# A change to a kernel

A Trainium2 kernel in Tile. Each change is traced through the code before it is run; then its result is given, and at the end why.

## The inputs

From the reference program:

~~~python
D_MODEL = 1024
BATCH = 1
SEQ = 256
DEPTH = 1
HEAD_DIM = 64
N_GROUPS = 4
GROUP_WIDTH = D_MODEL // N_GROUPS
H_FOX = GROUP_WIDTH // HEAD_DIM
H_DIFF = GROUP_WIDTH // HEAD_DIM
DIFF_QK_DIM = HEAD_DIM // 2
H_DSA = GROUP_WIDTH // HEAD_DIM
H_IDX = 4
D_IDX = 64
K_SEL_MAX = 256
CONV_CH = GROUP_WIDTH
CONV_WIDTH = 31
Q_BLOCK = 128
NUM_BUCKETS = 32
MAX_DISTANCE = 128
N_BIAS_HEADS = H_DIFF + H_DSA
N_EXPERTS = 32
TOP_K = 4
D_FF = D_MODEL
SWIGLU_LIMIT = 7.0
SWIGLU_ALPHA = 1.702
FORGET_BIAS_INIT = 4.0
DEEPNORM_ALPHA = (2 * DEPTH) ** 0.25
DEEPNORM_BETA = (8 * DEPTH) ** -0.25
LN_EPS = 1e-5
IN_WIDTHS = (GROUP_WIDTH, GROUP_WIDTH, GROUP_WIDTH, H_FOX,
             GROUP_WIDTH, GROUP_WIDTH, GROUP_WIDTH,
             GROUP_WIDTH, GROUP_WIDTH, GROUP_WIDTH, H_IDX * D_IDX, D_IDX, H_IDX,
             2 * CONV_CH)
N_IN = sum(IN_WIDTHS)
SPLIT_POINTS = tuple(sum(IN_WIDTHS[:i + 1]) for i in range(len(IN_WIDTHS) - 1))
V_SLOTS = (2, 6, 9)
F_SLOT = 3
~~~

The reference program's inputs, by name, type and shape:

~~~text
x: float32 [1, 256, 1024]
rel_bias: float32 [32, 8]
w_in: float32 [1, 1024, 3144]
forget_b: float32 [1, 4]
diff_lambda: float32 [1, 4, 32]
diff_norm_g: float32 [1, 64]
conv_w: float32 [1, 31, 256]
conv_b: float32 [1, 256]
conv_ln_g: float32 [1, 256]
conv_ln_b: float32 [1, 256]
w_out: float32 [1, 1024, 1024]
ln1_g: float32 [1, 1024]
ln1_b: float32 [1, 1024]
router_w: float32 [1, 1024, 32]
router_b: float32 [1, 32]
w_gu: float32 [1, 32, 1024, 2048]
b_gu: float32 [1, 32, 2048]
w_down: float32 [1, 32, 1024, 1024]
b_down: float32 [1, 32, 1024]
ln2_g: float32 [1, 1024]
ln2_b: float32 [1, 1024]
~~~

## The kernel

This version passes the check below.

~~~python
import math
from contextlib import ExitStack
import numpy as np
import concourse.bass as bass
import concourse.tile as tile
from concourse import mybir
from concourse.bass import ds
import concourse._compat as _compat
def _warn_once_fixed(msg, *args, **kwargs):
    pass
_compat.warn_once_per_call_stack = _warn_once_fixed
_compat.log.warn_once_per_call_stack = _warn_once_fixed
try:
    bass.log.warn_once_per_call_stack = _warn_once_fixed
except Exception:
    pass
F32 = mybir.dt.float32
I32 = mybir.dt.int32
AF = mybir.ActivationFunctionType
OP = mybir.AluOpType
AX = mybir.AxisListType
PSUM = bass.MemoryType.PSUM
L, D, E, CAP, SLOTS = 256, 1024, 32, 64, 64
ALPHA = 2 ** 0.25
EPS = 1e-5
LAMBDA_INIT = 0.8 - 0.6 * math.exp(0.0)
NEG = -1e30
BIG = 3e38
RING = 6
SLOT = 4096
_W = (256, 256, 256, 4, 256, 256, 256, 256, 256, 256, 256, 64, 4, 512)
_N = ("fq", "fk", "fv", "ff", "dq", "dk", "dv", "sq", "sk", "sv", "iq", "ik", "iw", "cu")
_OFF = {n: (sum(_W[:i]), w) for i, (n, w) in enumerate(zip(_N, _W))}
CHUNKS = (("iq", "ik", "ik", "iw", "ff"), ("cu",), ("sq", "sk"), ("sv", "fv"), ("fq", "fk"), ("dq", "dk"), ("dv",))
CW = [sum(_OFF[n][1] for n in c) for c in CHUNKS]
_CONST = [("ident", 128), ("tri", 128), ("strict", 128), ("iota", 64), ("causal", 256), ("ones", 128)]
_PAR = [("fb", 4), ("rb", 32), ("lam", 128), ("dng", 64), ("cw", 62), ("cb", 2), ("clg", 2), ("clb", 2),
        ("g1", 8), ("b1", 8), ("rw", 256)]
PK = {}
_o = 0
for _n, _w in _CONST + _PAR:
    PK[_n] = (_o, _w)
    _o += _w
PKW = _o
def _buckets():
    n = np.arange(L)
    nf = np.maximum(n, 1).astype(np.float32)
    large = 16 + (np.log(nf / np.float32(16)) / np.float32(math.log(128 / 16)) * np.float32(16)).astype(np.int32)
    return np.where(n < 16, n, np.minimum(large, 31))
def layout(x, rel_bias, w_in, forget_b, diff_lambda, diff_norm_g, conv_w, conv_b, conv_ln_g, conv_ln_b,
           w_out, ln1_g, ln1_b, router_w, router_b, w_gu, b_gu, w_down, b_down, ln2_g, ln2_b):
    f = np.float32
    A = {}
    A["xt"] = np.ascontiguousarray(x[0].T.reshape(8, 128, L).transpose(1, 0, 2))
    A["xs"] = np.ascontiguousarray(x[0].reshape(2, 128, D).transpose(1, 0, 2))
    for i, c in enumerate(CHUNKS):
        w = np.concatenate([w_in[0][:, _OFF[n][0]:_OFF[n][0] + _OFF[n][1]] for n in c], axis=1)
        A[f"wi{i}"] = np.ascontiguousarray(w.reshape(8, 128, CW[i]).transpose(1, 0, 2)).reshape(128, 8 * CW[i])
    wo = w_out[0].reshape(8, 128, D).transpose(1, 0, 2)
    A["wo0"] = np.ascontiguousarray(wo[:, 4:8]).reshape(128, SLOT)
    A["wo1"] = np.ascontiguousarray(wo[:, 0:4]).reshape(128, SLOT)
    we = np.empty((E, 6, 128, SLOT), f)
    we[:, 0:4].reshape(E, 4, 128, 2, 2, D)[...] = (
        w_gu[0].reshape(E, 4, 2, 128, D, 2).transpose(0, 1, 3, 2, 5, 4))
    we[:, 4:6].reshape(E, 2, 128, 4, D)[...] = w_down[0].reshape(E, 2, 4, 128, D).transpose(0, 1, 3, 2, 4)
    A["we"] = we
    A["bg"] = np.ascontiguousarray(
        b_gu[0].reshape(E, 2, 512, 2).transpose(3, 1, 0, 2).reshape(128, 512))
    A["bd"] = np.concatenate([b_down[0], ln1_g, ln1_b, ln2_g, ln2_b], axis=0)
    i = np.arange(128)
    P = {}
    P["ident"] = (i[:, None] == i[None]).astype(f)
    P["tri"] = (i[:, None] <= i[None]).astype(f)
    P["strict"] = (i[:, None] < i[None]).astype(f)
    P["iota"] = np.broadcast_to(np.arange(1, 65, dtype=f), (128, 64))
    k = np.arange(L)
    P["causal"] = np.where(k[None] <= i[:, None] + 128, 0.0, NEG).astype(f)
    P["ones"] = np.ones((128, 128), f)
    P["fb"] = np.broadcast_to(forget_b, (128, 4))
    P["rb"] = np.broadcast_to(router_b, (128, 32))
    P["lam"] = np.broadcast_to(diff_lambda.reshape(1, 128), (128, 128))
    P["dng"] = np.broadcast_to(diff_norm_g, (128, 64))
    P["cw"] = conv_w[0].T.reshape(2, 128, 31).transpose(1, 0, 2).reshape(128, 62)
    for n, a in (("cb", conv_b), ("clg", conv_ln_g), ("clb", conv_ln_b)):
        P[n] = a[0].reshape(2, 128).T
    P["g1"] = ln1_g[0].reshape(8, 128).T
    P["b1"] = ln1_b[0].reshape(8, 128).T
    P["rw"] = router_w[0].reshape(8, 128, 32).transpose(1, 0, 2).reshape(128, 256)
    A["pk"] = np.ascontiguousarray(np.concatenate([np.asarray(P[n], f) for n, _ in _CONST + _PAR], axis=1))
    dist = i[:, None] + 128 - k[None]
    t5 = rel_bias[_buckets()[np.maximum(dist, 0)]]
    t5 = np.where((dist >= 0)[..., None], t5, f(NEG)).astype(f)
    A["t5"] = np.ascontiguousarray(t5.transpose(0, 2, 1))
    return A
def body(ctx, tc, nc, A, out, dbg=None, cap=CAP):
    pk_p = ctx.enter_context(tc.tile_pool(name="pk", bufs=1))
    ring = ctx.enter_context(tc.tile_pool(name="ring", bufs=RING))
    ps = ctx.enter_context(tc.tile_pool(name="ps", bufs=1, space=PSUM))
    ctx.enter_context(tc.manual_schedule())
    V, S, T, G = nc.vector, nc.scalar, nc.tensor, nc.gpsimd
    def dump(name, t):
        if dbg and name in dbg:
            nc.sync.dma_start(dbg[name], t)
    def bank(tag, shape, name=None):
        return ps.tile(shape, F32, name=name or tag, tag=tag)
    srcs = [(A[f"wi{i}"], 8 * CW[i]) for i in range(len(CHUNKS))] + [(A["wo0"], SLOT), (A["wo1"], SLOT)]
    srcs += [(A["we"][e, c], SLOT) for e in range(E) for c in range(6)]
    tiles = []
    def prefetch():
        n = len(tiles)
        if n < len(srcs):
            src, w = srcs[n]
            t = ring.tile([128, SLOT], F32, name="w", tag="w")
            nc.sync.dma_start(t[:, :w], src)
            tiles.append(t)
    pk = pk_p.tile([128, PKW], F32, name="pkt")
    def par(n, a=None):
        o, w = PK[n]
        return pk[:, o:o + w]
    ident = par("ident")
    z = pk_p.tile([128, 2, D], F32, name="z")
    bg = pk_p.tile([128, 512], F32, name="bg")
    bd = pk_p.tile([36, D], F32, name="bd")
    rwg = pk_p.tile([128, 8, 32], F32, name="rwg")
    R1 = pk_p.tile([128, 2, 32], F32, name="R1")
    gates = pk_p.tile([128, 2, 32], F32, name="gates")
    flag = pk_p.tile([1, 1], I32, name="flag")
    fe = ExitStack()
    fp = fe.enter_context(tc.tile_pool(name="fe", bufs=1))
    fw = fe.enter_context(tc.tile_pool(name="few", bufs=2))
    xt = fp.tile([128, 8, L], F32, name="xt", tag="xt")
    nc.scalar.dma_start(xt, A["xt"])
    prefetch()
    nc.scalar.dma_start(pk, A["pk"])
    for _ in range(RING - 1):
        prefetch()
    t5 = fp.tile([128, 8, L], F32, name="t5", tag="t5")
    nc.gpsimd.dma_start(t5, A["t5"])
    nc.gpsimd.dma_start(bg, A["bg"])
    nc.gpsimd.dma_start(bd, A["bd"])
    half = pk_p.tile([128, 4], F32, name="half")
    V.memset(half, -0.5)
    def rsqrt(t):
        G.tensor_tensor(t, t, half[:, :t.shape[1]], op=OP.pow)
    def wi(i):
        return tiles[i][:, :8 * CW[i]].rearrange("p (k n) -> p k n", k=8)
    nbank = [0]
    def mbank(shape, name):
        t = bank(f"m{nbank[0] % 4}", shape, name)
        nbank[0] += 1
        return t
    def projT(i, c0, nb, dst, scale=1.0, width=128):
        w = wi(i)
        p = mbank([128, nb, L], "pj")
        for b in range(nb):
            for k in range(8):
                T.matmul(p[:, b], w[:, k, c0 + b * 128:c0 + (b + 1) * 128], xt[:, k], start=k == 0, stop=k == 7)
        if dst is not None:
            S.activation(dst, p, AF.Copy, scale=scale)
        return p
    def projR(i, c0, n, dst):
        w = wi(i)
        for tb in range(2):
            p = mbank([128, n], "pr")
            for k in range(8):
                T.matmul(p, xt[:, k, tb * 128:(tb + 1) * 128], w[:, k, c0:c0 + n], start=k == 0, stop=k == 7)
            S.activation(dst[:, tb], p, AF.Copy)
    iq = fp.tile([128, 2, L], F32, name="iq", tag="iq")
    ik = fp.tile([128, 1, L], F32, name="ik")
    iwf = fp.tile([128, 2, 8], F32, name="iwf")
    projT(0, 0, 2, iq)
    projT(0, 256, 1, ik)
    projR(0, 384, 8, iwf)
    prefetch()
    selm = [None, fp.tile([128, L], F32, name="selm1")]
    selm[0] = fp.tile([128, 128], F32, name="selm0")
    iw16 = fp.tile([128, 2, 4], F32, name="iw16")
    V.tensor_scalar(iw16, iwf[:, :, 0:4], 1.0 / 16, None, op0=OP.mult)
    isc = {}
    for qb in (1, 0):
        kl = 128 * (qb + 1)
        R = fw.tile([128, 2, 2, L], F32, name="R", tag="s4")
        pp = [bank(f"r{2 * (1 - qb) + par_}", [128, 2, L], "is") for par_ in range(2)]
        for h in range(4):
            r = slice(64 * (h % 2), 64 * (h % 2) + 64)
            T.matmul(pp[h % 2][:, h // 2, :kl], iq[r, h // 2, qb * 128:qb * 128 + 128], ik[r, 0, :kl],
                     start=True, stop=True)
        for par_ in range(2):
            S.activation(R[:, par_, :, :kl], pp[par_][:, :, :kl], AF.Relu)
        sc = fp.tile([128, L], F32, name=f"isc{qb}")[:, :kl]
        mask = par("causal")[:, L - kl:]
        for h in range(4):
            V.scalar_tensor_tensor(sc, R[:, h % 2, h // 2, :kl], iw16[:, qb, h:h + 1], mask if h == 0 else sc,
                                   op0=OP.mult, op1=OP.add)
        isc[qb] = sc
    def topk(qb):
        sc = isc[qb]
        for r in range(8):
            m8 = fw.tile([128, 8], F32, name="m8", tag="m8")
            V.max(m8, sc)
            V.match_replace(sc, m8, sc, -BIG)
        V.tensor_scalar(selm[qb], sc, -2e38, NEG, op0=OP.is_gt, op1=OP.mult)
    topk(1)
    topk(0)
    dbias = [fp.tile([128, 4, 128], F32, name="dbias0"), fp.tile([128, 4, L], F32, name="dbias1")]
    for qb in (0, 1):
        kl = 128 * (qb + 1)
        for h in range(4):
            G.tensor_tensor(dbias[qb][:, h], t5[:, 4 + h, L - kl:], selm[qb], op=OP.add)
    cga = fp.tile([128, 2, 30 + L], F32, name="cga")
    V.memset(cga[:, :, :30], 0.0)
    pa = projT(1, 0, 2, None)
    pg = projT(1, 256, 2, None)
    sg = fw.tile([128, 2, L], F32, name="sg", tag="s2")
    S.activation(sg, pg, AF.Sigmoid)
    V.tensor_tensor(cga[:, :, 30:], pa, sg, op=OP.mult)
    prefetch()
    cv = fp.tile([128, 2, L], F32, name="cv")
    cw = par("cw").rearrange("p (b j) -> p b j", b=2)
    for b in range(2):
        V.tensor_scalar(cv[:, b], cga[:, b, 0:L], cw[:, b, 0:1], par("cb")[:, b:b + 1], op0=OP.mult, op1=OP.add)
        for j in range(1, 31):
            V.scalar_tensor_tensor(cv[:, b], cga[:, b, j:j + L], cw[:, b, j:j + 1], cv[:, b],
                                   op0=OP.mult, op1=OP.add)
    sq = fp.tile([128, 2, L], F32, name="sq", tag="sq")
    sk = fp.tile([128, 2, L], F32, name="sk", tag="sk")
    projT(2, 0, 2, sq, 0.125)
    projT(2, 256, 2, sk)
    prefetch()
    sfv = fp.tile([128, 2, 512], F32, name="sfv")
    projR(3, 0, 512, sfv)
    prefetch()
    yT = fp.tile([128, 8, L], F32, name="yT")
    mx = fp.tile([128, 4, 2, 4], F32, name="mx")
    sm = fp.tile([128, 4, 2, 4], F32, name="sm")
    def scores64(q, k, qb, extra=None):
        kl = 128 * (qb + 1)
        pp = [bank(f"r{a}", [128, 2, L], "sc") for a in range(2)]
        for h in range(4):
            r = slice(64 * (h % 2), 64 * (h % 2) + 64)
            T.matmul(pp[h % 2][:, h // 2, :kl], q[r, h // 2, qb * 128:qb * 128 + 128], k[r, h // 2, :kl],
                     start=True, stop=extra is None)
            if extra is not None:
                extra(pp[h % 2][:, h // 2, :kl], h, qb)
        return pp
    def softmax(gi, qb, srcs_, biases, nm):
        kl = 128 * (qb + 1)
        Pt = fw.tile([128, nm, L], F32, name="Pt", tag="Pt")
        m = mx[:, gi, qb]
        s = sm[:, gi, qb]
        for i in range(nm):
            V.tensor_tensor_reduce(Pt[:, i, :kl], srcs_[i], biases[i], 1.0, -BIG, OP.add, OP.max, m[:, i:i + 1])
        V.tensor_scalar(m, m, -1.0, None, op0=OP.mult)
        for i in range(nm):
            S.activation(Pt[:, i, :kl], Pt[:, i, :kl], AF.Exp, bias=m[:, i:i + 1], accum_out=s[:, i:i + 1])
        V.reciprocal(s, s)
        return Pt, s
    def transp(Pt, qb, PT):
        if qb == 0:
            p = bank("r2", [128, 4, 128], "tp")
            for h in range(4):
                T.transpose(p[:, h], Pt[:, h, :128], ident)
            S.activation(PT[:, :, 0], p, AF.Copy)
        else:
            for hp in range(2):
                p = bank(f"r{3 - hp}", [128, 2, 2, 128], "tp")
                for a in range(2):
                    for kb in range(2):
                        T.transpose(p[:, a, kb], Pt[:, 2 * hp + a, kb * 128:kb * 128 + 128], ident)
                S.activation(PT[:, 2 * hp:2 * hp + 2, 1:3], p, AF.Copy)
    def attn64(gi, q, k, v, v0, biasf, y0, extra=None):
        PT = fp.tile([128, 4, 3, 128], F32, name="PT", tag="PT")
        for qb in (1, 0):
            kl = 128 * (qb + 1)
            pp = scores64(q, k, qb, extra)
            Pt, s = softmax(gi, qb, [pp[h % 2][:, h // 2, :kl] for h in range(4)],
                            [biasf(h, qb) for h in range(4)], 4)
            for h in range(4):
                V.tensor_scalar(Pt[:, h, :kl], Pt[:, h, :kl], s[:, h:h + 1], None, op0=OP.mult)
            transp(Pt, qb, PT)
        py = bank("r2", [128, 2, L], "py")
        for h in range(4):
            r = slice(64 * (h % 2), 64 * (h % 2) + 64)
            c = v0 + 64 * h
            T.matmul(py[r, h // 2], v[:, 0, c:c + 64], PT[:, h, 0:2], start=True, stop=False)
            T.matmul(py[r, h // 2, 128:], v[:, 1, c:c + 64], PT[:, h, 2], start=False, stop=True)
        S.activation(yT[:, y0:y0 + 2], py, AF.Copy)
    attn64(2, sq, sk, sfv, 0, lambda h, qb: dbias[qb][:, h], 4)
    fq = fp.tile([128, 2, L], F32, name="fq", tag="iq")
    fk = fp.tile([128, 2, L], F32, name="fk")
    projT(4, 0, 2, fq, 0.125)
    projT(4, 256, 2, fk)
    prefetch()
    lf = fp.tile([128, 2, 4], F32, name="lf")
    nlf = fp.tile([128, 2, 4], F32, name="nlf")
    fb = par("fb")[:, None, :].to_broadcast([128, 2, 4])
    V.tensor_tensor(lf, iwf[:, :, 4:8], fb, op=OP.add)
    V.tensor_scalar(nlf, lf, -1.0, None, op0=OP.mult)
    V.tensor_tensor(lf, lf, nlf, op=OP.min)
    S.activation(lf, lf, AF.Exp)
    S.activation(lf, lf, AF.Ln, bias=1.0)
    V.scalar_tensor_tensor(nlf, nlf, 0.0, lf, op0=OP.max, op1=OP.add)
    tri = par("tri")
    triw = fp.tile([128, L], F32, name="triw")
    V.tensor_copy(triw[:, :128], tri)
    V.memset(triw[:, 128:], 1.0)
    def decay(o, h, qb):
        kl = 128 * (qb + 1)
        T.matmul(o, nlf[:, 0, h:h + 1].to_broadcast([128, 128]), triw[:, :kl], start=False, stop=qb == 0)
        if qb:
            T.matmul(o[:, 128:], nlf[:, 1, h:h + 1].to_broadcast([128, 128]), tri, start=False, stop=True)
    attn64(0, fq, fk, sfv, 256, lambda h, qb: par("causal")[:, L - 128 * (qb + 1):], 0, decay)
    dq = fp.tile([128, 2, L], F32, name="dq", tag="sq")
    dk = fp.tile([128, 2, L], F32, name="dk", tag="sk")
    dv = fp.tile([128, 2, 256], F32, name="dv")
    projT(5, 0, 2, dq, 32 ** -0.5)
    projT(5, 256, 2, dk)
    prefetch()
    projR(6, 0, 256, dv)
    prefetch()
    lt = fp.tile([128, 2, 32], F32, name="lt")
    lam4 = par("lam").rearrange("p (a b c) -> p a b c", a=2, b=2)
    V.tensor_tensor(lt, lam4[:, :, 0], lam4[:, :, 1], op=OP.mult)
    ls = fp.tile([128, 2], F32, name="ls")
    V.tensor_reduce(ls, lt, AX.X, OP.add)
    S.activation(ls, ls, AF.Exp)
    nlam = fp.tile([128, 1], F32, name="nlam")
    V.tensor_tensor(nlam, ls[:, 1:2], ls[:, 0:1], op=OP.subtract)
    V.tensor_scalar(nlam, nlam, -LAMBDA_INIT, None, op0=OP.add)
    dng = fp.tile([128, 64], F32, name="dng")
    V.tensor_scalar(dng, par("dng"), 1.0 - LAMBDA_INIT, None, op0=OP.mult)
    PT = fp.tile([128, 4, 3, 128], F32, name="PTd", tag="PT")
    for qb in (1, 0):
        kl = 128 * (qb + 1)
        pp = [bank(f"r{a}", [128, 2, L], "ds") for a in range(4)]
        for hp in range(2):
            for a in range(4):
                r = slice(32 * a, 32 * a + 32)
                T.matmul(pp[a][:, hp, :kl], dq[r, hp, qb * 128:qb * 128 + 128], dk[r, hp, :kl], start=True, stop=True)
        Pd = fw.tile([128, 4, L], F32, name="Pd", tag="s4")
        for hp in range(2):
            Pt, s = softmax(1 + 2 * hp, qb, [pp[a][:, hp, :kl] for a in range(4)],
                            [t5[:, 2 * hp + a // 2, L - kl:] for a in range(4)], 4)
            s2 = s.rearrange("p (h m) -> p h m", m=2)[:, :, 1]
            V.tensor_scalar(s2, s2, nlam, None, op0=OP.mult)
            for j in range(2):
                d = Pd[:, 2 * hp + j, :kl]
                V.tensor_scalar(d, Pt[:, 2 * j, :kl], s[:, 2 * j:2 * j + 1], None, op0=OP.mult)
                V.scalar_tensor_tensor(d, Pt[:, 2 * j + 1, :kl], s[:, 2 * j + 1:2 * j + 2], d, op0=OP.mult, op1=OP.add)
        transp(Pd, qb, PT)
        py = bank("r1", [128, 4, 64], "pyd")
        for h in range(4):
            for kb in range(qb + 1):
                T.matmul(py[:, h], PT[:, h, qb + kb], dv[:, kb, 64 * h:64 * h + 64], start=kb == 0, stop=kb == qb)
        yd = fw.tile([128, 4, 64], F32, name="yd", tag="s2")
        y2 = fw.tile([128, 4, 64], F32, name="y2", tag="s2")
        rs = fw.tile([128, 4], F32, name="rs", tag="rs")
        S.activation(yd, py, AF.Copy)
        V.tensor_tensor(y2, yd, yd, op=OP.mult)
        V.tensor_reduce(rs, y2, AX.X, OP.add)
        V.tensor_scalar(rs, rs, 1.0 / 64, EPS, op0=OP.mult, op1=OP.add)
        rsqrt(rs)
        V.tensor_tensor(yd, yd, rs[:, :, None].to_broadcast([128, 4, 64]), op=OP.mult)
        V.tensor_tensor(yd, yd, dng[:, None, :].to_broadcast([128, 4, 64]), op=OP.mult)
        p = bank("r0", [128, 2, 128], "tyd")
        for a in range(2):
            T.transpose(p[:, a], yd[:, 2 * a:2 * a + 2].rearrange("p a b -> p (a b)"), ident)
        S.activation(yT[:, 2:4, qb * 128:qb * 128 + 128], p, AF.Copy)
    pz = bank("r1", [128, 2, 2, 128], "pz")
    for tb in range(2):
        pc = bank(f"r{2 + tb}", [128, 2, 128], "pc")
        for b in range(2):
            T.transpose(pc[:, b], cv[:, b, tb * 128:tb * 128 + 128], ident)
        st = fw.tile([128, 6], F32, name="st", tag="st")
        mv = fw.tile([128, 2], F32, name="mv", tag="mv")
        V.bn_stats(st, pc.rearrange("p a b -> p (a b)"))
        V.bn_aggr(mv, st)
        V.tensor_scalar(mv[:, 1:2], mv[:, 1:2], EPS, None, op0=OP.add)
        rsqrt(mv[:, 1:2])
        cz = fw.tile([128, 2, 128], F32, name="cz", tag="cz")
        V.tensor_scalar(cz, pc, mv[:, 0:1], mv[:, 1:2], op0=OP.subtract, op1=OP.mult)
        for b in range(2):
            T.transpose(pz[:, b, tb], cz[:, b], ident)
    for b in range(2):
        cs = fw.tile([128, L], F32, name="cs", tag="s2")
        cl = fw.tile([128, L], F32, name="cl", tag="s2")
        src = pz[:, b].rearrange("p a b -> p (a b)")
        S.activation(cl, src, AF.Identity, bias=par("clb")[:, b:b + 1], scale=par("clg")[:, b:b + 1])
        S.activation(cs, src, AF.Sigmoid, bias=par("clb")[:, b:b + 1], scale=par("clg")[:, b:b + 1])
        V.tensor_tensor(yT[:, 6 + b], cl, cs, op=OP.mult)
    dump("yT", yT)
    xs = fp.tile([128, 2, D], F32, name="xs", tag="xt")
    nc.scalar.dma_start(xs, A["xs"])
    mix = [[bank(f"m{2 * tb + n}", [128, 512], "mix") for n in range(2)] for tb in range(2)]
    order = (4, 5, 6, 7, 0, 1, 2, 3)
    for tb in range(2):
        for i, k in enumerate(order):
            w = tiles[7 + i // 4].rearrange("p (k n) -> p k n", k=4)
            for n in range(2):
                T.matmul(mix[tb][n], yT[:, k, tb * 128:tb * 128 + 128], w[:, i % 4, n * 512:n * 512 + 512],
                         start=i == 0, stop=i == 7)
    prefetch()
    prefetch()
    V.tensor_tensor(rwg, par("rw").rearrange("p (k e) -> p k e", k=8),
                    par("g1")[:, :, None].to_broadcast([128, 8, 32]), op=OP.mult)
    def layernorm_stats(v, tb):
        st = fw2.tile([128, 2, 6], F32, name="lst", tag="lst")
        mv = fw2.tile([128, 2], F32, name="lmv", tag="lmv")
        for n in range(2):
            V.bn_stats(st[:, n], v[:, n * 512:n * 512 + 512])
        V.bn_aggr(mv, st)
        V.tensor_scalar(mv[:, 1:2], mv[:, 1:2], EPS, None, op0=OP.add)
        rsqrt(mv[:, 1:2])
        return mv
    fw2 = pk_p
    zT = fp.tile([128, 8, L], F32, name="zT", tag="t5")
    pl = [bank("r0", [128, 32], "pl0"), bank("r1", [128, 32], "pl1")]
    rw = par("rw").rearrange("p (k e) -> p k e", k=8)
    for tb in range(2):
        for k in range(8):
            T.matmul(pl[tb], par("b1")[:, k:k + 1].to_broadcast([128, 128]), rw[:, k], start=k == 0, stop=False)
    for tb in range(2):
        for n in range(2):
            V.scalar_tensor_tensor(z[:, tb, n * 512:n * 512 + 512], xs[:, tb, n * 512:n * 512 + 512], ALPHA,
                                   mix[tb][n], op0=OP.mult, op1=OP.add)
        mv = layernorm_stats(z[:, tb], tb)
        V.tensor_scalar(z[:, tb], z[:, tb], mv[:, 0:1], mv[:, 1:2], op0=OP.subtract, op1=OP.mult)
        for g in range(2):
            p = bank(f"r{2 + g}", [128, 4, 128], "zt")
            for a in range(4):
                k = 4 * g + a
                T.transpose(p[:, a], z[:, tb, k * 128:k * 128 + 128], ident)
            S.activation(zT[:, 4 * g:4 * g + 4, tb * 128:tb * 128 + 128], p, AF.Copy)
        for k in range(8):
            T.matmul(pl[tb], zT[:, k, tb * 128:tb * 128 + 128], rwg[:, k], start=False, stop=k == 7)
    lg = fp.tile([128, 2, 36], F32, name="lg")
    lr = fp.tile([128, 2, 36], F32, name="lr")
    m8 = fp.tile([128, 2, 8], F32, name="rm8")
    m4 = fp.tile([128, 2, 8], F32, name="rm4")
    sel = fp.tile([128, 2, 32], F32, name="sel")
    gs = fp.tile([128, 2], F32, name="gs")
    nm = fp.tile([128, 2], F32, name="nm")
    V.memset(lg[:, :, 32:], BIG)
    V.memset(m4[:, :, 4:], BIG)
    for tb in range(2):
        V.tensor_tensor(lg[:, tb, :32], pl[tb], par("rb"), op=OP.add)
        V.max(m8[:, tb], lg[:, tb, :32])
        V.tensor_copy(m4[:, tb, :4], m8[:, tb, :4])
        V.match_replace(lr[:, tb], m4[:, tb], lg[:, tb], -BIG)
        V.tensor_scalar(sel[:, tb], lr[:, tb, :32], -2e38, None, op0=OP.is_lt)
        V.tensor_scalar(nm[:, tb:tb + 1], m8[:, tb, 0:1], -1.0, None, op0=OP.mult)
        S.activation(gates[:, tb], lg[:, tb, :32], AF.Exp, bias=nm[:, tb:tb + 1])
    V.tensor_tensor(gates, gates, sel, op=OP.mult)
    V.tensor_reduce(gs, gates, AX.X, OP.add)
    V.reciprocal(gs, gs)
    V.tensor_tensor(gates, gates, gs[:, :, None].to_broadcast([128, 2, 32]), op=OP.mult)
    pr = [bank("r2", [128, 32], "pr0"), bank("r3", [128, 32], "pr1")]
    T.matmul(pr[0], par("strict"), sel[:, 0], start=True, stop=True)
    T.matmul(pr[1], par("ones"), sel[:, 0], start=True, stop=False)
    T.matmul(pr[1], par("strict"), sel[:, 1], start=False, stop=True)
    for tb in range(2):
        V.scalar_tensor_tensor(R1[:, tb], pr[tb], 1.0, sel[:, tb], op0=OP.add, op1=OP.mult)
    dump("z", z)
    dump("R1", R1)
    dump("gates", gates)
    fe.close()
    mo = ctx.enter_context(tc.tile_pool(name="mo", bufs=1))
    mw = ctx.enter_context(tc.tile_pool(name="mw", bufs=2))
    iota = par("iota")
    R1m = mo.tile([128, 2, 32], F32, name="R1m")
    if cap == CAP:
        R1m = R1
    else:
        V.scalar_tensor_tensor(R1m, R1, cap + 0.5, R1, op0=OP.is_lt, op1=OP.mult)
    fm = mo.tile([128, 1], F32, name="fm")
    V.tensor_reduce(fm, R1.rearrange("p a b -> p (a b)"), AX.X, OP.max)
    gT = mo.tile([32, L], F32, name="gT")
    acc = [[bank(f"m{2 * tb + n}", [128, 512], "acc") for n in range(2)] for tb in range(2)]
    def build_P(e0, ne):
        P = mw.tile([128, 2, 4, SLOTS], F32, name="P", tag="P")[:, :, :ne]
        PG = mw.tile([128, 2, 4, 2, SLOTS], F32, name="PG", tag="PG")[:, :, :ne]
        for tb in range(2):
            V.tensor_tensor(P[:, tb], iota[:, None, :].to_broadcast([128, ne, SLOTS]),
                            R1m[:, tb, e0:e0 + ne, None].to_broadcast([128, ne, SLOTS]), op=OP.is_equal)
        for tb in range(2):
            V.tensor_tensor(PG[:, tb], P[:, tb, :, None, :].to_broadcast([128, ne, 2, SLOTS]),
                            gates[:, tb, e0:e0 + ne, None, None].to_broadcast([128, ne, 2, SLOTS]), op=OP.mult)
        return P, PG
    def gather(P, ne, XG, pair, tag):
        p = bank(tag, [128, 2, 4 * SLOTS], "ga")[:, :, :ne * SLOTS]
        for a in range(2):
            k = 2 * pair + a
            for tb in range(2):
                T.matmul(p[:, a], z[:, tb, k * 128:k * 128 + 128], P[:, tb].rearrange("p a b -> p (a b)"),
                         start=tb == 0, stop=tb == 1)
        for a in range(2):
            k = 2 * pair + a
            S.activation(XG[:, k].rearrange("p a b -> p (a b)"), p[:, a], AF.Identity, bias=par("b1")[:, k:k + 1],
                         scale=par("g1")[:, k:k + 1])
    def bias_mm(g, u, onehot):
        for q in range(4):
            o = (g if q < 2 else u)[64 * (q % 2):64 * (q % 2) + 64]
            T.matmul(o, onehot(q), bg[32 * q:32 * q + 32], start=True, stop=False, skip_group_check=True)
    def gate_up(g, u, w, xg, ch):
        w = w.rearrange("p (k q n) -> p k q n", k=2, q=4)
        for a in range(2):
            k = 2 * ch + a
            for q in range(4):
                o = (g if q < 2 else u)[64 * (q % 2):64 * (q % 2) + 64]
                T.matmul(o, xg(k), w[:, a, q], start=False, stop=k == 7, skip_group_check=True)
    def act(g, u):
        gc = mw.tile([128, 512], F32, name="gc", tag="gc")
        sg = mw.tile([128, 512], F32, name="sg", tag="sgm")
        uc = mw.tile([128, 512], F32, name="uc", tag="uc")
        V.tensor_scalar(gc, g, 7.0, None, op0=OP.min)
        S.activation(sg, gc, AF.Sigmoid, scale=1.702)
        V.tensor_scalar(uc, u, 7.0, -7.0, op0=OP.min, op1=OP.max)
        V.scalar_tensor_tensor(uc, uc, 1.0, gc, op0=OP.add, op1=OP.mult)
        V.tensor_tensor(uc, uc, sg, op=OP.mult)
        return uc
    def h_trans(h):
        p = bank("r2", [128, 4, 128], "ht")
        for j in range(4):
            T.transpose(p[:, j], h[:, j * 128:j * 128 + 128], ident)
        hT = mw.tile([128, 4, 128], F32, name="hT", tag="hT")
        S.activation(hT, p, AF.Copy)
        return hT
    def down(y, w, hT, c):
        w = w.rearrange("p (k n) -> p k n", k=4)
        for j in range(4):
            for n in range(2):
                T.matmul(y[64 * n:64 * n + 64], hT[:, j, 64 * c:64 * c + 64], w[:, j, n * 512:n * 512 + 512],
                         start=(c == 0 and j == 0), stop=(c == 1 and j == 3), skip_group_check=True)
    def pg_trans(PG, j):
        p = bank("r2", [128, 2, 128], "pgt")
        for tb in range(2):
            T.transpose(p[:, tb], PG[:, tb, j].rearrange("p a b -> p (a b)"), ident)
        t = mw.tile([128, 2, 128], F32, name="pgT", tag="pgT")
        S.activation(t, p, AF.Copy)
        return t
    def scatter(acc_, pgT, ys, start, stop):
        for tb in range(2):
            for n in range(2):
                T.matmul(acc_[tb][n], pgT[64 * n:64 * n + 64, tb], ys[64 * n:64 * n + 64], start=start, stop=stop,
                         skip_group_check=True)
    groups = [2, 2] + [4] * 7
    g0 = [sum(groups[:i]) for i in range(len(groups))]
    PGs, XGs = {}, {}
    def start_group(gi):
        P, PG = build_P(g0[gi], groups[gi])
        PGs[gi] = PG
        XG = mw.tile([128, 8, 4, SLOTS], F32, name="XG", tag="XG")[:, :, :groups[gi]]
        XGs[gi] = XG
        return P
    P = start_group(0)
    for pair in range(4):
        gather(P, groups[0], XGs[0], pair, f"r{2 + pair % 2}")
    pt = bank("r1", [32, L], "gt")
    for tb in range(2):
        T.transpose(pt[:, tb * 128:tb * 128 + 128], gates[:, tb], ident)
    S.activation(gT, pt, AF.Copy)
    for tb in range(2):
        for n in range(2):
            T.matmul(acc[tb][n], gT[:, tb * 128:tb * 128 + 128], bd[0:32, n * 512:n * 512 + 512], start=True, stop=False,
                     skip_group_check=True)
    g2 = mo.tile([128, D], F32, name="g2")
    b2 = mo.tile([128, D], F32, name="b2")
    ax = mo.tile([128, 2, D], F32, name="ax")
    def rows(j, dst, scale=1.0):
        for n in range(2):
            p = bank("r3", [128, 512], "rw")
            T.matmul(p, ident[0:36, 32 + j:33 + j].to_broadcast([36, 128]), bd[:, n * 512:n * 512 + 512],
                     start=True, stop=True)
            S.activation(dst[:, n * 512:n * 512 + 512], p, AF.Copy, scale=scale)
    def residual():
        rows(0, g2, ALPHA)
        rows(1, b2, ALPHA)
        for tb in range(2):
            G.tensor_tensor(ax[:, tb], z[:, tb], g2, op=OP.mult)
            G.tensor_tensor(ax[:, tb], ax[:, tb], b2, op=OP.add)
    def overflow_flag():
        p = bank("r3", [1, 128], "fl")
        T.transpose(p, fm, ident)
        fv = mo.tile([1, 1], F32, name="fv")
        V.tensor_reduce(fv, p, AX.X, OP.max)
        V.tensor_copy(flag, fv)
    e = 0
    pend = None
    for gi, ne in enumerate(groups):
        nxt = None
        for j in range(ne):
            g = bank("r0", [128, 512], "g")
            u = bank("r1", [128, 512], "u")
            base = 9 + 6 * e
            bias_mm(g, u, lambda q: ident[32 * q:32 * q + 32, 32 * q + e:32 * q + e + 1].to_broadcast([32, 64]))
            for c in range(4):
                gate_up(g, u, tiles[base + c], lambda k: XGs[gi][:, k, j], c)
                prefetch()
                if c == 0 and pend is not None:
                    scatter(acc, *pend, False, False)
                    pend = None
                if c == 1:
                    pgT = pg_trans(PGs[gi], j)
                if c == 2 and e == 4:
                    residual()
                if c == 2 and e == 5:
                    overflow_flag()
                if c == 2 and e == 24:
                    rows(2, g2)
                    rows(3, b2)
            h = act(g, u)
            if gi + 1 < len(groups):
                if j == 0:
                    nxt = start_group(gi + 1)
                for pair in range(4 * j // ne, 4 * (j + 1) // ne):
                    gather(nxt, groups[gi + 1], XGs[gi + 1], pair, "r3")
            hT = h_trans(h)
            y = bank("r3", [128, 512], "y")
            for c in range(2):
                down(y, tiles[base + 4 + c], hT, c)
                prefetch()
            ys = mw.tile([128, 512], F32, name="ys", tag="ys")
            S.activation(ys, y, AF.Copy)
            pend = (pgT, ys)
            e += 1
    scatter(acc, *pend, False, True)
    o = mo.tile([128, 2, D], F32, name="o")
    def finish(tb):
        mv = layernorm_stats(ax[:, tb], tb)
        V.scalar_tensor_tensor(o[:, tb], ax[:, tb], mv[:, 0:1], g2, op0=OP.subtract, op1=OP.mult)
        V.scalar_tensor_tensor(o[:, tb], o[:, tb], mv[:, 1:2], b2, op0=OP.mult, op1=OP.add)
        nc.sync.dma_start(out[0, tb * 128:tb * 128 + 128], o[:, tb])
    def add_acc(acc_, tb):
        for n in range(2):
            V.tensor_tensor(ax[:, tb, n * 512:n * 512 + 512], ax[:, tb, n * 512:n * 512 + 512], acc_[tb][n], op=OP.add)
    for tb in range(2):
        add_acc(acc, tb)
        finish(tb)
    over = nc.values_load(flag, min_val=0, max_val=L)
    with tc.If(over > cap):
        with tc.For_i(0, E, 1) as i:
            wt = []
            for c in range(6):
                t = ring.tile([128, SLOT], F32, name="w", tag="w")
                nc.sync.dma_start(t, A["we"][ds(i, 1), c].rearrange("o p n -> p (o n)"))
                wt.append(t)
            r1 = mw.tile([128, 2, 1], F32, name="r1e", tag="r1e")
            ge = mw.tile([128, 2, 1], F32, name="gee", tag="gee")
            oh = mw.tile([128, 4], F32, name="ohe", tag="ohe")
            V.tensor_copy(r1, R1[:, :, ds(i, 1)])
            V.tensor_copy(ge, gates[:, :, ds(i, 1)])
            V.tensor_copy(oh, ident.rearrange("p (q e) -> p q e", q=4)[:, :, ds(i, 1)].rearrange("p q o -> p (q o)"))
            for r0 in range(cap, L, SLOTS):
                rs = mw.tile([128, 2, 1], F32, name="rse", tag="rse")
                V.tensor_scalar(rs, r1, float(-r0), None, op0=OP.add)
                P = mw.tile([128, 2, 4, SLOTS], F32, name="P", tag="P")[:, :, :1]
                PG = mw.tile([128, 2, 4, 2, SLOTS], F32, name="PG", tag="PG")[:, :, :1]
                for tb in range(2):
                    V.tensor_scalar(P[:, tb, 0], iota, rs[:, tb], None, op0=OP.is_equal)
                    V.tensor_scalar(PG[:, tb, 0], P[:, tb, 0:1].to_broadcast([128, 2, SLOTS]), ge[:, tb], None, op0=OP.mult)
                XG = mw.tile([128, 8, 4, SLOTS], F32, name="XG", tag="XG")[:, :, :1]
                for pair in range(4):
                    gather(P, 1, XG, pair, "r3")
                g = bank("r0", [128, 512], "g")
                u = bank("r1", [128, 512], "u")
                bias_mm(g, u, lambda q: oh[32 * q:32 * q + 32, q:q + 1].to_broadcast([32, 64]))
                for c in range(4):
                    gate_up(g, u, wt[c], lambda k: XG[:, k, 0], c)
                pgT = pg_trans(PG, 0)
                hT = h_trans(act(g, u))
                y = bank("r3", [128, 512], "y")
                for c in range(2):
                    down(y, wt[4 + c], hT, c)
                ys = mw.tile([128, 512], F32, name="ys", tag="ys")
                S.activation(ys, y, AF.Copy)
                acc2 = [[bank(f"m{2 * tb + n}", [128, 512], "acc") for n in range(2)] for tb in range(2)]
                scatter(acc2, pgT, ys, True, True)
                for tb in range(2):
                    add_acc(acc2, tb)
        for tb in range(2):
            finish(tb)
_OUTS = [((1, L, D), "float32")]
def kernel(**inputs):
    import concourse.bacc as _bacc
    import concourse.tile as _tile
    from concourse.bass_utils import run_bass_kernel_spmd as _run
    arrays = layout(**{n: np.asarray(a) for n, a in inputs.items()})
    nc = _bacc.Bacc("TRN2", target_bir_lowering=False, num_devices=1)
    A = {}
    feed = {}
    for n, a in arrays.items():
        feed[f"in_{n}_dram"] = a
        A[n] = nc.dram_tensor(f"in_{n}_dram", a.shape, mybir.dt.from_np(a.dtype), kind="ExternalInput").ap()
    out = nc.dram_tensor("out_0_dram", _OUTS[0][0], F32, kind="ExternalOutput").ap()
    with _tile.TileContext(nc) as tc:
        with ExitStack() as ctx:
            body(ctx, tc, nc, A, out)
    r = _run(nc, [feed], core_ids=[0])
    return r.results[0]["out_0_dram"]
~~~

## The check

Each version is built for the chip and then run in the instruction-level simulator with its race detector on. The run must end, and the outputs must be finite and agree with the reference within bounds. A version can fail by a data race, a semaphore race, a deadlock, NaN or inf, wrong values, a read of memory that it has not written, or a refusal by the build. The simulator fills memory that was never written with NaN and refuses most reads of bytes that still belong to an earlier tile. Tile gives a tile its slot at its first write; tiles of one tag take their slots in the order in which the code first writes them, while other ready work may be reordered; a deadlock over slots is found when the kernel is built.

## Change 1, to the kernel above

~~~diff
--- before.py
+++ after.py
@@ -20,13 +20,14 @@
 OP = mybir.AluOpType
 AX = mybir.AxisListType
 PSUM = bass.MemoryType.PSUM
-L, D, E, CAP, SLOTS = 256, 1024, 32, 64, 64
+PE, DVE, ACT = mybir.EngineType.PE, mybir.EngineType.DVE, mybir.EngineType.Activation
+L, D, E, SLOTS = 256, 1024, 32, 64
 ALPHA = 2 ** 0.25
 EPS = 1e-5
 LAMBDA_INIT = 0.8 - 0.6 * math.exp(0.0)
 NEG = -1e30
 BIG = 3e38
-RING = 6
+RING = 7
 SLOT = 4096
 _W = (256, 256, 256, 4, 256, 256, 256, 256, 256, 256, 256, 64, 4, 512)
 _N = ("fq", "fk", "fv", "ff", "dq", "dk", "dv", "sq", "sk", "sv", "iq", "ik", "iw", "cu")
@@ -92,7 +93,7 @@
     t5 = np.where((dist >= 0)[..., None], t5, f(NEG)).astype(f)
     A["t5"] = np.ascontiguousarray(t5.transpose(0, 2, 1))
     return A
-def body(ctx, tc, nc, A, out, dbg=None, cap=CAP):
+def body(ctx, tc, nc, A, out, dbg=None):
     pk_p = ctx.enter_context(tc.tile_pool(name="pk", bufs=1))
     ring = ctx.enter_context(tc.tile_pool(name="ring", bufs=RING))
     ps = ctx.enter_context(tc.tile_pool(name="ps", bufs=1, space=PSUM))
@@ -118,13 +119,12 @@
         o, w = PK[n]
         return pk[:, o:o + w]
     ident = par("ident")
-    z = pk_p.tile([128, 2, D], F32, name="z")
     bg = pk_p.tile([128, 512], F32, name="bg")
     bd = pk_p.tile([36, D], F32, name="bd")
     rwg = pk_p.tile([128, 8, 32], F32, name="rwg")
     R1 = pk_p.tile([128, 2, 32], F32, name="R1")
     gates = pk_p.tile([128, 2, 32], F32, name="gates")
-    flag = pk_p.tile([1, 1], I32, name="flag")
+    cnt = pk_p.tile([1, E], I32, name="cnt")
     fe = ExitStack()
     fp = fe.enter_context(tc.tile_pool(name="fe", bufs=1))
     fw = fe.enter_context(tc.tile_pool(name="few", bufs=2))
@@ -172,14 +172,12 @@
     projT(0, 256, 1, ik)
     projR(0, 384, 8, iwf)
     prefetch()
-    selm = [None, fp.tile([128, L], F32, name="selm1")]
-    selm[0] = fp.tile([128, 128], F32, name="selm0")
     iw16 = fp.tile([128, 2, 4], F32, name="iw16")
     V.tensor_scalar(iw16, iwf[:, :, 0:4], 1.0 / 16, None, op0=OP.mult)
     isc = {}
     for qb in (1, 0):
         kl = 128 * (qb + 1)
-        R = fw.tile([128, 2, 2, L], F32, name="R", tag="s4")
+        R = fp.tile([128, 2, 2, L], F32, name="R", tag="s4")
         pp = [bank(f"r{2 * (1 - qb) + par_}", [128, 2, L], "is") for par_ in range(2)]
         for h in range(4):
             r = slice(64 * (h % 2), 64 * (h % 2) + 64)
@@ -199,14 +197,14 @@
             m8 = fw.tile([128, 8], F32, name="m8", tag="m8")
             V.max(m8, sc)
             V.match_replace(sc, m8, sc, -BIG)
-        V.tensor_scalar(selm[qb], sc, -2e38, NEG, op0=OP.is_gt, op1=OP.mult)
+        V.tensor_scalar(sc, sc, -2e38, NEG, op0=OP.is_gt, op1=OP.mult)
+    topk(0)
     topk(1)
-    topk(0)
-    dbias = [fp.tile([128, 4, 128], F32, name="dbias0"), fp.tile([128, 4, L], F32, name="dbias1")]
+    dbias = [fp.tile([128, 4, 128], F32, name="dbias0"), t5[:, 4:8]]
     for qb in (0, 1):
         kl = 128 * (qb + 1)
         for h in range(4):
-            G.tensor_tensor(dbias[qb][:, h], t5[:, 4 + h, L - kl:], selm[qb], op=OP.add)
+            G.tensor_tensor(dbias[qb][:, h], t5[:, 4 + h, L - kl:], isc[qb], op=OP.add)
     cga = fp.tile([128, 2, 30 + L], F32, name="cga")
     V.memset(cga[:, :, :30], 0.0)
     pa = projT(1, 0, 2, None)
@@ -269,7 +267,7 @@
                         T.transpose(p[:, a, kb], Pt[:, 2 * hp + a, kb * 128:kb * 128 + 128], ident)
                 S.activation(PT[:, 2 * hp:2 * hp + 2, 1:3], p, AF.Copy)
     def attn64(gi, q, k, v, v0, biasf, y0, extra=None):
-        PT = fp.tile([128, 4, 3, 128], F32, name="PT", tag="PT")
+        PT = pk_p.tile([128, 4, 3, 128], F32, name="PT", tag="z")
         for qb in (1, 0):
             kl = 128 * (qb + 1)
             pp = scores64(q, k, qb, extra)
@@ -329,7 +327,7 @@
     V.tensor_scalar(nlam, nlam, -LAMBDA_INIT, None, op0=OP.add)
     dng = fp.tile([128, 64], F32, name="dng")
     V.tensor_scalar(dng, par("dng"), 1.0 - LAMBDA_INIT, None, op0=OP.mult)
-    PT = fp.tile([128, 4, 3, 128], F32, name="PTd", tag="PT")
+    PT = pk_p.tile([128, 4, 3, 128], F32, name="PTd", tag="z")
     for qb in (1, 0):
         kl = 128 * (qb + 1)
         pp = [bank(f"r{a}", [128, 2, L], "ds") for a in range(4)]
@@ -337,7 +335,7 @@
             for a in range(4):
                 r = slice(32 * a, 32 * a + 32)
                 T.matmul(pp[a][:, hp, :kl], dq[r, hp, qb * 128:qb * 128 + 128], dk[r, hp, :kl], start=True, stop=True)
-        Pd = fw.tile([128, 4, L], F32, name="Pd", tag="s4")
+        Pd = fp.tile([128, 4, L], F32, name="Pd", tag="s4")
         for hp in range(2):
             Pt, s = softmax(1 + 2 * hp, qb, [pp[a][:, hp, :kl] for a in range(4)],
                             [t5[:, 2 * hp + a // 2, L - kl:] for a in range(4)], 4)
@@ -413,6 +411,7 @@
         rsqrt(mv[:, 1:2])
         return mv
     fw2 = pk_p
+    z = pk_p.tile([128, 2, D], F32, name="z", tag="z")
     zT = fp.tile([128, 8, L], F32, name="zT", tag="t5")
     pl = [bank("r0", [128, 32], "pl0"), bank("r1", [128, 32], "pl1")]
     rw = par("rw").rearrange("p (k e) -> p k e", k=8)
@@ -460,6 +459,10 @@
     T.matmul(pr[1], par("strict"), sel[:, 1], start=False, stop=True)
     for tb in range(2):
         V.scalar_tensor_tensor(R1[:, tb], pr[tb], 1.0, sel[:, tb], op0=OP.add, op1=OP.mult)
+    pn = bank("r0", [1, E], "pn")
+    for tb in range(2):
+        T.matmul(pn, par("ones")[:, 0:1], sel[:, tb], start=tb == 0, stop=tb == 1)
+    V.tensor_copy(cnt, pn)
     dump("z", z)
     dump("R1", R1)
     dump("gates", gates)
@@ -467,21 +470,14 @@
     mo = ctx.enter_context(tc.tile_pool(name="mo", bufs=1))
     mw = ctx.enter_context(tc.tile_pool(name="mw", bufs=2))
     iota = par("iota")
-    R1m = mo.tile([128, 2, 32], F32, name="R1m")
-    if cap == CAP:
-        R1m = R1
-    else:
-        V.scalar_tensor_tensor(R1m, R1, cap + 0.5, R1, op0=OP.is_lt, op1=OP.mult)
-    fm = mo.tile([128, 1], F32, name="fm")
-    V.tensor_reduce(fm, R1.rearrange("p a b -> p (a b)"), AX.X, OP.max)
     gT = mo.tile([32, L], F32, name="gT")
     acc = [[bank(f"m{2 * tb + n}", [128, 512], "acc") for n in range(2)] for tb in range(2)]
     def build_P(e0, ne):
-        P = mw.tile([128, 2, 4, SLOTS], F32, name="P", tag="P")[:, :, :ne]
+        P = mo.tile([128, 2, 4, SLOTS], F32, name="P", tag="P")[:, :, :ne]
         PG = mw.tile([128, 2, 4, 2, SLOTS], F32, name="PG", tag="PG")[:, :, :ne]
         for tb in range(2):
             V.tensor_tensor(P[:, tb], iota[:, None, :].to_broadcast([128, ne, SLOTS]),
-                            R1m[:, tb, e0:e0 + ne, None].to_broadcast([128, ne, SLOTS]), op=OP.is_equal)
+                            R1[:, tb, e0:e0 + ne, None].to_broadcast([128, ne, SLOTS]), op=OP.is_equal)
         for tb in range(2):
             V.tensor_tensor(PG[:, tb], P[:, tb, :, None, :].to_broadcast([128, ne, 2, SLOTS]),
                             gates[:, tb, e0:e0 + ne, None, None].to_broadcast([128, ne, 2, SLOTS]), op=OP.mult)
@@ -509,8 +505,8 @@
                 o = (g if q < 2 else u)[64 * (q % 2):64 * (q % 2) + 64]
                 T.matmul(o, xg(k), w[:, a, q], start=False, stop=k == 7, skip_group_check=True)
     def act(g, u):
-        gc = mw.tile([128, 512], F32, name="gc", tag="gc")
-        sg = mw.tile([128, 512], F32, name="sg", tag="sgm")
+        gc = mo.tile([128, 512], F32, name="gc", tag="gc")
+        sg = mo.tile([128, 512], F32, name="sg", tag="sgm")
         uc = mw.tile([128, 512], F32, name="uc", tag="uc")
         V.tensor_scalar(gc, g, 7.0, None, op0=OP.min)
         S.activation(sg, gc, AF.Sigmoid, scale=1.702)
@@ -518,11 +514,12 @@
         V.scalar_tensor_tensor(uc, uc, 1.0, gc, op0=OP.add, op1=OP.mult)
         V.tensor_tensor(uc, uc, sg, op=OP.mult)
         return uc
-    def h_trans(h):
+    def h_trans(h, hT=None):
         p = bank("r2", [128, 4, 128], "ht")
         for j in range(4):
             T.transpose(p[:, j], h[:, j * 128:j * 128 + 128], ident)
-        hT = mw.tile([128, 4, 128], F32, name="hT", tag="hT")
+        if hT is None:
+            hT = mo.tile([128, 4, 128], F32, name="hT", tag="hT")
         S.activation(hT, p, AF.Copy)
         return hT
     def down(y, w, hT, c):
@@ -531,11 +528,12 @@
             for n in range(2):
                 T.matmul(y[64 * n:64 * n + 64], hT[:, j, 64 * c:64 * c + 64], w[:, j, n * 512:n * 512 + 512],
                          start=(c == 0 and j == 0), stop=(c == 1 and j == 3), skip_group_check=True)
-    def pg_trans(PG, j):
+    def pg_trans(PG, j, t=None):
         p = bank("r2", [128, 2, 128], "pgt")
         for tb in range(2):
             T.transpose(p[:, tb], PG[:, tb, j].rearrange("p a b -> p (a b)"), ident)
-        t = mw.tile([128, 2, 128], F32, name="pgT", tag="pgT")
+        if t is None:
+            t = mw.tile([128, 2, 128], F32, name="pgT", tag="pgT")
         S.activation(t, p, AF.Copy)
         return t
     def scatter(acc_, pgT, ys, start, stop):
@@ -578,12 +576,38 @@
         for tb in range(2):
             G.tensor_tensor(ax[:, tb], z[:, tb], g2, op=OP.mult)
             G.tensor_tensor(ax[:, tb], ax[:, tb], b2, op=OP.add)
-    def overflow_flag():
-        p = bank("r3", [1, 128], "fl")
-        T.transpose(p, fm, ident)
-        fv = mo.tile([1, 1], F32, name="fv")
-        V.tensor_reduce(fv, p, AX.X, OP.max)
-        V.tensor_copy(flag, fv)
+    XGx = mo.tile([128, 8, SLOTS], F32, name="XGx")
+    hTx = [mo.tile([128, 4, 128], F32, name=f"hTx{p}") for p in range(3)]
+    pgTx = [mo.tile([128, 2, 128], F32, name=f"pgTx{p}") for p in range(3)]
+    Px = mo.tile([128, 2, 1, SLOTS], F32, name="Px")
+    PGx = mo.tile([128, 2, 1, 2, SLOTS], F32, name="PGx")
+    ysx = mo.tile([128, 512], F32, name="ysx")
+    def extra_up(e, base, n, onehot, p=1):
+        with tc.If(n > p * SLOTS):
+            for tb in range(2):
+                V.tensor_scalar(Px[:, tb, 0], iota, float(p * SLOTS), R1[:, tb, e:e + 1], op0=OP.add, op1=OP.is_equal)
+                V.tensor_scalar(PGx[:, tb, 0], Px[:, tb].to_broadcast([128, 2, SLOTS]), gates[:, tb, e:e + 1], None,
+                                op0=OP.mult)
+            for pair in range(4):
+                gather(Px, 1, XGx[:, :, None], pair, f"r{2 + pair % 2}")
+            g = bank("r0", [128, 512], "g")
+            u = bank("r1", [128, 512], "u")
+            bias_mm(g, u, onehot)
+            for c in range(4):
+                gate_up(g, u, tiles[base + c], lambda k: XGx[:, k], c)
+            pg_trans(PGx, 0, pgTx[p - 1])
+            h_trans(act(g, u), hTx[p - 1])
+            if p < 3:
+                extra_up(e, base, n, onehot, p + 1)
+    def extra_down(base, n, p=1):
+        with tc.If(n > p * SLOTS):
+            y = bank("r3", [128, 512], "y")
+            for c in range(2):
+                down(y, tiles[base + 4 + c], hTx[p - 1], c)
+            S.activation(ysx, y, AF.Copy)
+            scatter(acc, pgTx[p - 1], ysx, False, False)
+            if p < 3:
+                extra_down(base, n, p + 1)
     e = 0
     pend = None
     for gi, ne in enumerate(groups):
@@ -592,10 +616,11 @@
             g = bank("r0", [128, 512], "g")
             u = bank("r1", [128, 512], "u")
             base = 9 + 6 * e
-            bias_mm(g, u, lambda q: ident[32 * q:32 * q + 32, 32 * q + e:32 * q + e + 1].to_broadcast([32, 64]))
+            onehot = lambda q: ident[32 * q:32 * q + 32, 32 * q + e:32 * q + e + 1].to_broadcast([32, 64])
+            n = nc.values_load(cnt[:, e:e + 1], engines=(PE, DVE, ACT), min_val=0, max_val=L)
+            bias_mm(g, u, onehot)
             for c in range(4):
                 gate_up(g, u, tiles[base + c], lambda k: XGs[gi][:, k, j], c)
-                prefetch()
                 if c == 0 and pend is not None:
                     scatter(acc, *pend, False, False)
                     pend = None
@@ -603,8 +628,6 @@
                     pgT = pg_trans(PGs[gi], j)
                 if c == 2 and e == 4:
                     residual()
-                if c == 2 and e == 5:
-                    overflow_flag()
                 if c == 2 and e == 24:
                     rows(2, g2)
                     rows(3, b2)
@@ -614,17 +637,22 @@
                     nxt = start_group(gi + 1)
                 for pair in range(4 * j // ne, 4 * (j + 1) // ne):
                     gather(nxt, groups[gi + 1], XGs[gi + 1], pair, "r3")
+            extra_up(e, base, n, onehot)
+            for c in range(4):
+                prefetch()
             hT = h_trans(h)
             y = bank("r3", [128, 512], "y")
             for c in range(2):
                 down(y, tiles[base + 4 + c], hT, c)
-                prefetch()
             ys = mw.tile([128, 512], F32, name="ys", tag="ys")
             S.activation(ys, y, AF.Copy)
             pend = (pgT, ys)
+            extra_down(base, n)
+            for c in range(2):
+                prefetch()
             e += 1
     scatter(acc, *pend, False, True)
-    o = mo.tile([128, 2, D], F32, name="o")
+    o = z
     def finish(tb):
         mv = layernorm_stats(ax[:, tb], tb)
         V.scalar_tensor_tensor(o[:, tb], ax[:, tb], mv[:, 0:1], g2, op0=OP.subtract, op1=OP.mult)
@@ -636,49 +664,6 @@
     for tb in range(2):
         add_acc(acc, tb)
         finish(tb)
-    over = nc.values_load(flag, min_val=0, max_val=L)
-    with tc.If(over > cap):
-        with tc.For_i(0, E, 1) as i:
-            wt = []
-            for c in range(6):
-                t = ring.tile([128, SLOT], F32, name="w", tag="w")
-                nc.sync.dma_start(t, A["we"][ds(i, 1), c].rearrange("o p n -> p (o n)"))
-                wt.append(t)
-            r1 = mw.tile([128, 2, 1], F32, name="r1e", tag="r1e")
-            ge = mw.tile([128, 2, 1], F32, name="gee", tag="gee")
-            oh = mw.tile([128, 4], F32, name="ohe", tag="ohe")
-            V.tensor_copy(r1, R1[:, :, ds(i, 1)])
-            V.tensor_copy(ge, gates[:, :, ds(i, 1)])
-            V.tensor_copy(oh, ident.rearrange("p (q e) -> p q e", q=4)[:, :, ds(i, 1)].rearrange("p q o -> p (q o)"))
-            for r0 in range(cap, L, SLOTS):
-                rs = mw.tile([128, 2, 1], F32, name="rse", tag="rse")
-                V.tensor_scalar(rs, r1, float(-r0), None, op0=OP.add)
-                P = mw.tile([128, 2, 4, SLOTS], F32, name="P", tag="P")[:, :, :1]
-                PG = mw.tile([128, 2, 4, 2, SLOTS], F32, name="PG", tag="PG")[:, :, :1]
-                for tb in range(2):
-                    V.tensor_scalar(P[:, tb, 0], iota, rs[:, tb], None, op0=OP.is_equal)
-                    V.tensor_scalar(PG[:, tb, 0], P[:, tb, 0:1].to_broadcast([128, 2, SLOTS]), ge[:, tb], None, op0=OP.mult)
-                XG = mw.tile([128, 8, 4, SLOTS], F32, name="XG", tag="XG")[:, :, :1]
-                for pair in range(4):
-                    gather(P, 1, XG, pair, "r3")
-                g = bank("r0", [128, 512], "g")
-                u = bank("r1", [128, 512], "u")
-                bias_mm(g, u, lambda q: oh[32 * q:32 * q + 32, q:q + 1].to_broadcast([32, 64]))
-                for c in range(4):
-                    gate_up(g, u, wt[c], lambda k: XG[:, k, 0], c)
-                pgT = pg_trans(PG, 0)
-                hT = h_trans(act(g, u))
-                y = bank("r3", [128, 512], "y")
-                for c in range(2):
-                    down(y, wt[4 + c], hT, c)
-                ys = mw.tile([128, 512], F32, name="ys", tag="ys")
-                S.activation(ys, y, AF.Copy)
-                acc2 = [[bank(f"m{2 * tb + n}", [128, 512], "acc") for n in range(2)] for tb in range(2)]
-                scatter(acc2, pgT, ys, True, True)
-                for tb in range(2):
-                    add_acc(acc2, tb)
-        for tb in range(2):
-            finish(tb)
 _OUTS = [((1, L, D), "float32")]
 def kernel(**inputs):
     import concourse.bacc as _bacc
~~~

### Trace

1. The diff, in order.
- Constants: `CAP` goes, three engine names arrive, `RING` 6→7.
- `body` loses `cap`. `z` leaves its place, and `flag` becomes `cnt` [1,32] I32.
- `selm` goes. `R` moves to `fp` tag `s4` (one slot), the mask is written over `sc`, and `topk` order swaps. `dbias[1]` becomes `t5[:, 4:8]`.
- `PT`/`PTd` move to `pk_p` tag `z`, `Pd` to `fp` tag `s4`, and `z` is allocated late under tag `z`.
- `pn` in bank r0 feeds `cnt`.
- `R1m` and `fm` go. `P`, `gc`, `sgm`, `hT` drop to one slot in `mo`. `h_trans` and `pg_trans` take an optional target.
- `overflow_flag` gives way to `extra_up`/`extra_down`, nested conditionals on `n`, with `XGx`, `hTx`, `pgTx`, `Px`, `PGx`, `ysx`.
- `prefetch` calls move behind them. `o = z`. The fallback loop goes.

2. Does the space fit? Sizes in bytes per partition, rounded to 32.
- `pk_p`: 5600 + 8192 + 2048 + 4096 + 1024 + 256 + 256 + 128 + 32 (`half`) + 64 + 32 (layernorm) = 21728. The ring is 7×16384 = 114688.
- `fp`: `xt`, `t5`, `yT` 24576; `iq`, `sq`, `sk`, `fk`, `dv`, `cv`, `dbias0` 14336; `s4`, `sfv` 8192; `ik`, two `isc`, `triw` 4096; `cga` 2304; the small tiles 2016. Total 55520.
- `few`: 2×7296 = 14592. Front end total 206528.
- `mo`: 1024 + 2048 + 6144 + 8192 + 8192 + 2048 + 6144 + 3072 + 512 + 1024 + 2048 = 40448. `mw`: 2×(4096 + 8192 + 2048 + 1024 + 2048) = 34816.
- Expert total: 21728 + 114688 + 40448 + 34816 = 211680.
The Trainium skill, on the SBUF page, gives about 208 KiB usable. That leaves about 1,200 bytes: tight, but it fits unless the builder reserves more.

3. Does the ring of 7 still line up? Seven loads start (tiles 0..6), seven follow projections 0..6 (7..13), and two follow the mix (14, 15). Tile n takes the slot of n−7, so tile 7 follows `projR(0, ...)` on tile 0, and tiles 14, 15 replace 7, 8 after the mix.
Expert 0 uses 9..14, all issued. Its four late calls load 16..19 over 9..12 after `extra_up`, and two more load 20, 21 over 13, 14 after `extra_down`. Expert 1 uses 15..20 and finds 22 issued. For a middle expert the offset is the same: 6e+16 tiles issued against 6e+15 needed. At e = 31 tiles 195..200 are needed; all 201 were issued and `if n < len(srcs)` stops the rest. No load waits on an instruction placed after it.

4. Is `t5` corrupted by the in-place bias? `for qb in (0, 1)` reads `t5[:, 4 + h, 128:]` into `dbias0` first, then overwrites rows 4..7 with exact element overlap. The differential heads read `t5[:, 2 * hp + a // 2]`, rows 0..3 only. `isc[0]` and `isc[1]` are both finished masks by then, and swapping two independent `topk` calls changes no value.

5. Single-slot `s4`: `R` for qb 0 is written after Vector has read `R` for qb 1, and those reads precede any need for the new one. `Pd` for qb 0 waits for the transposes of qb 1, which stand earlier on TensorE. At qb 0 only `:kl` = 128 columns are written and `transp` reads `:128`.

6. Tag `z` holds PT, PT, PTd, z in succession. PTd is last read by the `pyd` matmuls; `z` is first written by the residual `scalar_tensor_tensor` much later. 6144 bytes fit the 8192-byte slot.

7. `pn`: lhsT [128,1], rhs [128,32], output [1,32], with start on tb 0 and stop on tb 1. Bank r0 held `pl0`, whose Vector read produced `sel`, so it is already consumed. Vector copies fp32 from PSUM into I32 in SBUF; the counts are exact integers up to 256.

8. Overflow arithmetic: `iota` + 64p equals `R1` for ranks 65..128, 129..192, 193..256 at p = 1, 2, 3. The guard `n > p * SLOTS` reaches p = 3 only above 192, and nesting is sound because each guard implies the one outside it.
The `tensor_scalar` mixes an immediate with a [128,1] fp32 pointer; the skill's DVE scalar-operand page allows an immediate beside another scalar. `Px[:, tb]` [128,1,64] broadcasts to [128,2,64]; `XGx[:, :, None]` gives `XG[:, k]` [128,1,64]; `pgTx` rows 64n..64n+63 match `ysx`.

9. Could `uc` deadlock? Main `h` holds one of two slots until `h_trans(h)`, which comes after `extra_up`. Nested calls write three more `uc` tiles. The p = 1 tile takes the second slot and is last read by its own `h_trans` before p = 2 writes, likewise p = 2 before p = 3. Slots come from a free pool, so the free one is reused; a strict rotation would instead wait on `h`. The described allocation closes this, with residual doubt.
`gc`, `sgm`, `hT` at one slot are each consumed before their next write. `P` of group gi+1 is built in group gi, after all gathers from the earlier `P`.

10. PSUM inside the conditionals: extra `g`, `u` reuse r0, r1 after `act(g, u)` read them. r2 and r3 are each evacuated by ScalarE before their next write. `scatter(acc, ..., False, False)` adds to banks whose group was opened by the `gT` matmuls; the pending main scatter may follow it, since sums commute. The two row halves target different `acc[tb][n]` banks.

11. Do the branches cover every engine used? The bodies use TensorE, Vector and ScalarE only; the value is loaded on `(PE, DVE, ACT)`. No DMA or GpSimd instruction is inside. `hTx` and `pgTx` are read in `extra_down` under the same guards that wrote them, so an untaken branch reads nothing unwritten. How waits and slot claims inside an untaken branch are balanced lies in unprinted scheduler lines.

12. `o = z`: `z` is last read by the `extra_up` gathers of e = 31 and by `residual()` at e = 4, whose result `ax` feeds `add_acc`. `finish(tb)` writes `z[:, tb]` afterwards, a tracked write-after-read. `onehot` captures `e` but is called before `e += 1`; no body-level loop rebinds `n` before `extra_down`.

13. No fault follows from the printed lines. The riskiest access is the nested `uc` write while `h` is live, closed by each extra `uc` being consumed in `h_trans(act(g, u), hTx[p - 1])` before the next. Behind it stand the margin of about 1,200 bytes and tiles first written inside conditionals. A pass is forecast.

Verdict before the run: it passes the check (chance of passing: 71 in 100).

### Result

The version deadlocked.

~~~text
DeadlockException: Deadlock detected!
Tile w_1461 (needed by I-1462, InstDMACopy from kernel.py::115) is waiting for a slot of tag 'w' (without tag= or offset=, a tile's tag is its name) of pool 'ring' (bufs=7); all of that tag's slots are held by w_386, w_409, w_523, w_658, w_680, w_918, w_920.
Tile uc_1271 (needed by I-1194, BassTileConditionalBlock from kernel.py::586) is waiting for a slot of tag 'uc' (without tag= or offset=, a tile's tag is its name) of pool 'mw' (bufs=2); only 1 of that tag's slots is held (by uc_1167), but this control-flow block can't start until as many are free as its body uses.
If the tiles on a line above must be live at the same time, raise bufs= for their tag or give some of them another tag.
  line 680, in kernel: with _tile.TileContext(nc) as tc:
~~~

## Trying a fix

`uc_1271` is asked for by a `BassTileConditionalBlock` that cannot start until enough slots of tag `uc` (bufs=2) are free for its body. One is held, by `uc_1167`: the main `h = act(g, u)`, live until `hT = h_trans(h)`, which change 1 places after `extra_up(e, base, n, onehot)`. One slot is free, so the body, which calls `act` at p = 1, 2 and 3, likely counts both. The block waits for `h`, and `h_trans` stands behind the block. The `w` line follows: `w_1461` needs one of 7 ring slots, and expert 0's tiles 9..12 stay in use by the blocked `gate_up` calls. A repair can release `h` before the block. Moving `h_trans` up does so without space; a separate 2048-byte tile exceeds the margin of about 1,200 bytes. `extra_down` allocates no `uc`.

~~~diff
--- before.py
+++ after.py
@@ -638,8 +638,8 @@
                 for pair in range(4 * j // ne, 4 * (j + 1) // ne):
                     gather(nxt, groups[gi + 1], XGs[gi + 1], pair, "r3")
+            hT = h_trans(h)
             extra_up(e, base, n, onehot)
             for c in range(4):
                 prefetch()
-            hT = h_trans(h)
             y = bank("r3", [128, 512], "y")
             for c in range(2):
~~~

With `h` read by `h_trans(h)` first, both `uc` slots are free when the block starts. The main `hT` stays live across it, but the extras write `hTx`, not tag `hT`, and bank r2 is evacuated by ScalarE. No space is added. Remaining risks are a body count of three `uc` tiles, the one-slot `gc` and `sgm` in the nested bodies, and tiles first written inside conditionals. These leave a pass likelier than not. Chance of passing: 70 in 100.

The patched version passed the check.

The pass confirms that reading `h` before the block removes the deadlock: it cures the fault for the check; the patched version was not run on a chip. The two runs fix the body's charge at two `uc` slots: one free slot was too few, and two were enough. Why its three `uc` tiles are charged as two lies in unprinted lines, and naming the held `w` tiles as expert 0's rests on step 3's count, not on the message. Given up is the freedom to start the extra work before the main `h_trans(h)`; the main `hT` now stays live across `extra_up`.

## Why change 1 failed

The message gives the deciding rule: a control-flow block "can't start until as many are free as its body uses". Slots are counted at the block's entry, not one `act` call at a time. Before the change, `act` also stood inside `tc.If(over > cap)`, but that block followed the last expert, when no `h` was live.

On a chip. The build stops while the instructions are being ordered, so no program exists and nothing reaches a chip.

The trace in hindsight. Step 9 asked the right question, counted the live `h` and the three nested tiles, and then closed it with "Slots come from a free pool, so the free one is reused". That treats the conditional body as straight-line code, taking slots one at a time. It was never checked whether a block must have its slots before it starts. The printed order `h = act(g, u)`, `extra_up(...)`, `h_trans(h)` was enough to raise that question.

Step 3's "No load waits on an instruction placed after it" holds in code order, yet the loads still stalled behind the block. Step 13 named the nested `uc` write as riskiest and rested on the same wrong reason. The byte sums in step 2 and the tile counts in step 3 recount correctly.

To carry over. When work is moved into a conditional block, for each pool tag its body allocates, count the tiles live across the block and see whether the slots left cover the body's whole use at entry. A free slot that the body could reuse one tile at a time may not be enough. The plain tile count is not the charge either: `gc` and `sgm` are each written three times in this block from one slot, and the patched version passes.
